# A change to a kernel

A Trainium2 kernel in Tile for eight cores. Each change is traced through the code before it is run; then its result is given, and at the end why.

## The inputs

From the reference program:

~~~python
D_MODEL = 2048
BATCH = 1
SEQ = 512
DEPTH = 1
CONV_WIDTH = D_MODEL // 2
ATTN_WIDTH = D_MODEL - CONV_WIDTH
DIFF_HEAD_DIM = 64
V_HEAD_DIM = 2 * DIFF_HEAD_DIM
N_DIFF_HEADS = ATTN_WIDTH // V_HEAD_DIM
CONV_KERNEL = 31
D_FF = -(-8 * D_MODEL // (3 * 256)) * 256
IN_WIDTH = 2 * CONV_WIDTH + 3 * ATTN_WIDTH
Q_BLOCK = 128
EPS = 1e-6
LN_EPS = 1e-5
kernel_name = "hymba_conformer_conv_diff_attn_swiglu"
_first_inputs = setup_float32
_narrow_inputs = setup_float32
~~~

The reference program's inputs, by name, type and shape, before any split over the cores:

~~~text
x: bfloat16 [1, 512, 2048]
norm1_g: bfloat16 [1, 2048]
w_in: bfloat16 [1, 2048, 5120]
conv_w: bfloat16 [1, 31, 1024]
conv_b: bfloat16 [1, 1024]
conv_ln_g: bfloat16 [1, 1024]
conv_ln_b: bfloat16 [1, 1024]
lam_q1: bfloat16 [1, 64]
lam_k1: bfloat16 [1, 64]
lam_q2: bfloat16 [1, 64]
lam_k2: bfloat16 [1, 64]
subln_g: bfloat16 [1, 128]
w_out: bfloat16 [1, 2048, 2048]
norm2_g: bfloat16 [1, 2048]
w_gate: bfloat16 [1, 2048, 5632]
w_up: bfloat16 [1, 2048, 5632]
w_down: bfloat16 [1, 5632, 2048]
final_g: bfloat16 [2048]
~~~

## The kernel

This version passes the check below.

~~~python
import numpy as np
import ml_dtypes
import concourse.bass as bass
import concourse.tile as tile
from concourse import mybir
BF = mybir.dt.bfloat16
F32 = mybir.dt.float32
AF = mybir.ActivationFunctionType
OP = mybir.AluOpType
AX = mybir.AxisListType
MESH = ("core_a", "core_b", "hbm")
GROUPS = [list(range(8))]
EPS = 1e-6
LN_EPS = 1e-5
def input_shard_spec():
    return {
        "conv_w": (None, None, MESH),
        "conv_b": (None, MESH),
        "conv_ln_g": (None, MESH),
        "conv_ln_b": (None, MESH),
        "norm2_g": (None, MESH),
        "w_out": (None, None, MESH),
        "w_gate": (None, None, MESH),
        "w_up": (None, None, MESH),
        "w_down": (None, MESH, None),
    }
def _constants():
    p = np.arange(128)
    ident = np.eye(128, dtype=np.float32)
    mask = np.where(p[None, :] <= p[:, None], 0.0, -1e30).astype(np.float32)
    sel = np.zeros((128, 8, 128), np.float32)
    for r in range(8):
        for t in range(16):
            for g in range(8):
                sel[16 * r + t, g, 8 * t + g] = 1.0
    rep = np.zeros((128, 128), np.float32)
    for g in range(8):
        rep[g, g::8] = 1.0
    grp = (p[:, None] // 8 == p[None, :] // 8).astype(np.float32) / 2048
    selb = np.zeros((128, 4, 128), np.float32)
    for i in range(4):
        selb[i, i] = 1.0
        selb[4 + i, i] = 1.0
    small = np.concatenate([ident, mask, rep, selb.reshape(128, 512)], 1).astype(ml_dtypes.bfloat16)
    return small, sel.reshape(128, 1024).astype(ml_dtypes.bfloat16), grp
def kernel(tc, ins, outs):
    nc = tc.nc
    V, A, PE, PO, SP = nc.vector, nc.scalar, nc.tensor, nc.gpsimd, nc.sync
    out = outs[0]
    c_small, c_sel, c_grp = _constants()
    d_small = nc.inline_tensor(c_small, name="c_small")
    d_sel = nc.inline_tensor(c_sel, name="c_sel")
    d_grp = nc.inline_tensor(c_grp, name="c_grp")
    with (
        tc.sbuf_pool(name="w", bufs=1) as wp,
        tc.sbuf_pool(name="o1", bufs=1) as o1,
        tc.sbuf_pool(name="o2", bufs=1) as o2,
        tc.sbuf_pool(name="o3", bufs=1) as o3,
        tc.sbuf_pool(name="o4", bufs=1) as o4,
        tc.sbuf_pool(name="o5", bufs=1) as o5,
        tc.sbuf_pool(name="s", bufs=1) as sp,
        tc.sbuf_pool(name="r", bufs=2) as rp,
        tc.psum_pool(name="acc", bufs=4) as pacc,
        tc.psum_pool(name="tp", bufs=2) as ptp,
        tc.psum_pool(name="sc", bufs=2) as psc,
    ):
        pid = SP.partition_id()
        pidv = V.partition_id()
        w_in = o2.tile([128, 16, 5, 128], BF, name="w_in", offset=0)
        w_out = wp.tile([128, 16, 256], BF, name="w_out")
        w_g = wp.tile([128, 16, 2, 704], BF, name="w_g")
        w_m = wp.tile([128, 16, 2, 64], BF, name="w_m")
        xt = o1.tile([128, 2, 2048], BF, name="xt", offset=0)
        xown = wp.tile([128, 4, 256], BF, name="xown")
        small = wp.tile([128, 3, 128], BF, name="small")
        selb = wp.tile([8, 4, 128], BF, name="selb")
        sel = wp.tile([128, 8, 128], BF, name="sel")
        grp = wp.tile([128, 128], F32, name="grp")
        vecs = wp.tile([6, 128], BF, name="vecs")
        vecw = wp.tile([31, 128], BF, name="vecw")
        vec1 = wp.tile([16, 128], BF, name="vec1")
        lamv = wp.tile([1, 4, 64], BF, name="lamv")
        fg8 = wp.tile([8, 256], BF, name="fg8")
        ident, maskt, rep = small[:, 0, :], small[:, 1, :], small[:, 2, :]
        x = ins["x"]
        win_v = ins["w_in"][0, :, :].rearrange("(t p) (j c) -> p t j c", p=128, j=5)
        A.dma_start(out=small[:, 0, :], in_=d_small[:, 0:128])
        A.dma_start(out=vec1[:], in_=ins["norm1_g"][:, :].flatten().rearrange("(a b) -> a b", b=128))
        A.dma_start(out=xt[:, 1, :], in_=x[0, 128:256, :])
        A.dma_start(out=vecw[:], in_=ins["conv_w"][0, :, :])
        for t in range(1):
            for c in range(2):
                SP.dma_start(out=xt[:, t, 1024 * c:1024 * c + 1024], in_=x[0, t * 128:(t + 1) * 128, 1024 * c:1024 * c + 1024])
        row = 0
        for nm, n, eng in (("norm2_g", 2, PO), ("conv_b", 1, PO), ("conv_ln_g", 1, PO), ("conv_ln_b", 1, PO), ("subln_g", 1, PO)):
            eng.dma_start(out=vecs[row:row + n, :], in_=ins[nm][:, :].flatten().rearrange("(a b) -> a b", b=128))
            row += n
        PO.dma_start(out=selb[:].rearrange("p a b -> p (a b)"), in_=d_small[0:8, 384:896])
        PO.dma_start(out=small[:, 1:3, :].rearrange("p a b -> p (a b)"), in_=d_small[:, 128:384])
        for i, nm in enumerate(("lam_q1", "lam_k1", "lam_q2", "lam_k2")):
            PO.dma_start(out=lamv[:, i, :], in_=ins[nm][:, :])
        def load_in(js, n):
            for k in range(0, 16, n):
                for j in range(js.start, js.stop):
                    SP.dma_start(out=w_in[:, k:k + n, j, :], in_=win_v[:, k:k + n, j, bass.ds(pid * 128, 128)])
        xown_v = x[0, :, :].rearrange("(t p) c -> p t c", p=128)
        SP.dma_start(out=xown[:, 2:4, :], in_=xown_v[:, 2:4, bass.ds(pid * 256, 256)])
        load_in(slice(0, 2), 4)
        load_in(slice(2, 4), 4)
        load_in(slice(4, 5), 4)
        def load_late():
            PO.memset(w_out[0:1, 0, 0:2], 0.0)
            SP.dma_start(out=w_out[:], in_=ins["w_out"][0, :, :].rearrange("(t p) c -> p t c", p=128))
            SP.dma_start(out=xown[:, 0:2, :], in_=xown_v[:, 0:2, bass.ds(pid * 256, 256)])
            load_gu(0, [0])
            load_gu(1, [0])
        def load_misc():
            PO.memset(sel[0:1, 0, 0:2], 0.0)
            PO.memset(grp[0:1, 0:2], 0.0)
            SP.dma_start(out=fg8[:], in_=ins["final_g"][:].rearrange("(a b) -> a b", b=256))
            SP.dma_start(out=sel[:].rearrange("p a b -> p (a b)"), in_=d_sel[:, :])
            SP.dma_start(out=grp[:], in_=d_grp[:, :])
        def load_gu(q, js, gate=True):
            for j in js:
                nm = ("w_gate", "w_up")[j]
                if gate:
                    PO.memset(w_g[0:1, 4 * q, j, 0:2], 0.0)
                SP.dma_start(out=w_g[:, 4 * q:4 * q + 4, j, :],
                             in_=ins[nm][0, 512 * q:512 * q + 512, :].rearrange("(t p) c -> p t c", p=128))
        xT = o1.tile([128, 16, 256], BF, name="xT", offset=16384)
        xTb = o1.tile([128, 8, 2, 256], BF, name="xTb", offset=24576)
        xTv = [xT[:], xTb[:].rearrange("p a b c -> p (a b) c")]
        xTo = sp.tile([128, 2, 256], BF, name="xTo")
        ss_src = sp.tile([128, 2], F32, name="ss_src")
        ss_dst = sp.tile([128, 8, 2], F32, name="ss_dst")
        g1o = sp.tile([128, 2], F32, name="g1o")
        junko = sp.tile([128, 256], BF, name="junko")
        junk = o3.tile([128, 2048], BF, name="junk", offset=0)
        ssx = sp.tile([128, 4], F32, name="ssx")
        rsx = sp.tile([128, 4], F32, name="rsx")
        sv = sp.tile([128, 53], F32, name="sv")
        g1, g2, conv_b, ln_g, ln_b, subg, cw = (sv[:, 0:16], sv[:, 16:18], sv[:, 18:19], sv[:, 19:20],
                                                sv[:, 20:21], sv[:, 21:22], sv[:, 22:53])
        cwh = sp.tile([128, 31], F32, name="cwh")
        lnh = sp.tile([128, 2], F32, name="lnh")
        sub8 = sp.tile([128, 1], F32, name="sub8")
        diag = sp.tile([128, 31, 128], BF, name="diag")
        ones = sp.tile([128, 128], BF, name="ones")
        lams = sp.tile([128, 2], F32, name="lams")
        nlam = sp.tile([128, 1], F32, name="nlam")
        fg = sp.tile([128, 256], F32, name="fg")
        hpad = sp.tile([128, 542], BF, name="hpad")
        qT = sp.tile([128, 512], BF, name="qT")
        kT = sp.tile([128, 512], BF, name="kT")
        vt = sp.tile([128, 4, 128], BF, name="vt")
        H = range(2)
        mixT = [[o4.tile([128, 8, 256], BF, name=f"mixT{h}{i}", offset=8192 * h + 4096 * i) for i in range(2)] for h in H]
        hT = [o5.tile([128, 8, 2, 256], BF, name=f"hT{h}", offset=8192 * h) for h in H]
        st_src = [sp.tile([128, 4], F32, name=f"st_src{h}") for h in H]
        st_dst = [sp.tile([128, 8, 4], F32, name=f"st_dst{h}") for h in H]
        xs_src = [sp.tile([128, 2], F32, name=f"xs_src{h}") for h in H]
        xs_dst = [sp.tile([128, 8, 2], F32, name=f"xs_dst{h}") for h in H]
        avg = sp.tile([128, 2], BF, name="avg")
        mconv = [sp.tile([128, 256], BF, name=f"mconv{h}") for h in H]
        mattn = [sp.tile([128, 256], BF, name="mattn")] * 2
        hown = [sp.tile([128, 2, 256], BF, name=f"hown{h}") for h in H]
        fin_src = {}
        V.memset(ones[:], 1.0)
        V.memset(avg[:, 0:1], 1.0 / 1024)
        V.memset(avg[:, 1:2], 1.0 / 2048)
        V.memset(hpad[:, 0:30], 0.0)
        nhalf = sp.tile([128, 4], F32, name="nhalf")
        V.memset(nhalf[:], -0.5)
        def pw(o, i):
            PO.tensor_tensor(out=o, in0=i, in1=nhalf[:, 0:i.shape[1]], op=OP.pow)
        hl = sp.tile([128, 8], BF, name="hl")
        hlx = sp.tile([128, 8], BF, name="hlx")
        V.memset(hlx[:], 0.0)
        def tpf(name):
            return ptp.tile([128, 512], F32, name=name, tag="tp")
        def acc(name):
            return pacc.tile([128, 512], F32, name=name, tag="acc")
        def tps():
            return ptp.tile([128, 1024], BF, name="tpb", tag="tp")
        def scb(name):
            return psc.tile([128, 512], F32, name=name, tag="sc")
        def prep_g1():
            p = tps()
            PE.transpose(p[:, 0:16], vec1[:], ident[0:16, 0:16])
            V.tensor_copy(out=sv[:, 0:16], in_=p[:, 0:16])
        def prep_cw():
            p = tps()
            PE.transpose(p[:, 0:31], vecw[:], ident[0:31, 0:31])
            V.tensor_copy(out=sv[:, 22:53], in_=p[:, 0:31])
            V.tensor_scalar(out=cwh[:], in0=cw, scalar1=0.5, scalar2=None, op0=OP.mult)
        def prep_vec():
            p = tps()
            PE.transpose(p[:, 0:6], vecs[:], ident[0:6, 0:6])
            V.tensor_copy(out=sv[:, 16:22], in_=p[:, 0:6])
            V.tensor_scalar(out=lnh[:], in0=sv[:, 19:21], scalar1=0.5, scalar2=None, op0=OP.mult)
            V.tensor_scalar(out=sub8[:], in0=subg, scalar1=0.8, scalar2=None, op0=OP.mult)
        def prep_lam():
            pl = tpf("pl")
            PE.matmul(pl[:, 0:256], lhsT=ones[0:1, :], rhs=lamv[:].rearrange("p a b -> p (a b)"), start=True, stop=True)
            lsb = rp.tile([128, 4, 64], F32, name="lsb", tag="f32", bufs=6)
            V.tensor_copy(out=lsb[:].rearrange("p a b -> p (a b)"), in_=pl[:, 0:256])
            lamt = rp.tile([128, 4, 64], F32, name="lamt", tag="f32", bufs=6)[:, 0:2, :]
            for i in range(2):
                V.tensor_tensor(out=lamt[:, i, :], in0=lsb[:, 2 * i, :], in1=lsb[:, 2 * i + 1, :], op=OP.mult)
            V.reduce_sum(out=lams[:], in_=lamt, axis=AX.X)
            le = rp.tile([128, 2], F32, name="le")
            A.activation(out=le[:], in_=lams[:], func=AF.Exp)
            lst["le"] = le
        def prep_nlam():
            le = lst["le"]
            V.tensor_tensor(out=nlam[:], in0=le[:, 1:2], in1=le[:, 0:1], op=OP.subtract)
            V.tensor_scalar(out=nlam[:], in0=nlam[:], scalar1=-0.2, scalar2=None, op0=OP.add)
        def prep_fg():
            pf = tpf("pf")
            PE.matmul(pf[:, 0:256], lhsT=rep[0:8, :], rhs=fg8[:], start=True, stop=True)
            A.copy(out=fg[:], in_=pf[:, 0:256])
        def prep_diag(js, eng):
            for j in js:
                eng.tensor_scalar(out=diag[:, j, :], in0=ident, scalar1=cw[:, j:j + 1], scalar2=0.5, op0=OP.mult, op1=OP.mult)
        def hilo(v, n, hl):
            V.tensor_copy(out=hl[:, 0:n], in_=v)
            V.tensor_tensor(out=hl[:, 4:4 + n], in0=v, in1=hl[:, 0:n], op=OP.subtract)
        def hl_row(hl):
            p = tps()
            PE.transpose(p[0:8, 0:128], hl[:], ident)
            row = rp.tile([8, 128], BF, name="row")
            A.copy(out=row[:], in_=p[0:8, 0:128])
            return row
        def bcast(ps, row, n):
            for i in range(n):
                PE.matmul(ps[:, 128 * i:128 * i + 128], lhsT=selb[:, i, :], rhs=row[:], start=True, stop=True)
        def norm_x(t):
            A.activation(out=junk[:], in_=xt[:, t, :], func=AF.Square, accum_out=ssx[:, t:t + 1])
        def rs_x(h):
            v = rsx[:, 2 * h:2 * h + 2]
            if h == 1:
                V.reduce_sum(out=ssx[:, 2:4], in_=ss_dst[:].rearrange("p r f -> p f r"), axis=AX.X)
            V.tensor_scalar(out=v, in0=ssx[:, 2 * h:2 * h + 2], scalar1=1.0 / 2048, scalar2=EPS, op0=OP.mult, op1=OP.add)
            pw(v, v)
        def rs_xb(h):
            rs_xhl(h)
            rs_xrow()
        def rs_xhl(h):
            hilo(rsx[:, 2 * h:2 * h + 2], 2, hlx)
        def rs_xrow():
            lst["x"] = hl_row(hlx)
        def rs_x2(h):
            ps = tpf("prx")
            bcast(ps, lst["x"], 2)
            A.copy(out=rsb[:, 256 * h:256 * h + 256], in_=ps[:, 0:256])
        def xpose(t, hf):
            xpose_cp(t, hf, xpose_pe(t, hf))
        def xpose_pe(t, hf):
            p = pacc.tile([128, 1024], BF, name="xp", tag="acc")
            pv = p[:].rearrange("p (k t) -> p k t", k=8)
            for i in range(8):
                kt = 8 * hf + i
                PE.transpose(pv[:, i, :], xt[:, t, 128 * kt:128 * kt + 128], ident)
            return pv
        def xpose_cp(t, hf, pv):
            ks = slice(8 * hf, 8 * hf + 8)
            V.tensor_tensor(out=xT[:, ks, 128 * t:128 * t + 128], in0=pv,
                            in1=g1[:, ks].unsqueeze(2).to_broadcast([128, 8, 128]), op=OP.mult)
        def own_x():
            p = tps()
            for t in range(2):
                for ct in range(2):
                    PE.transpose(p[:, 256 * ct + 128 * t:256 * ct + 128 * t + 128], xown[:, 2 + t, 128 * ct:128 * ct + 128], ident)
            V.tensor_copy(out=g1o[:], in_=sv[:, bass.ds(pidv * 2, 2)])
            for ct in range(2):
                V.tensor_scalar(out=xTo[:, ct, :], in0=p[:, 256 * ct:256 * ct + 256], scalar1=g1o[:, ct:ct + 1], scalar2=None, op0=OP.mult)
            for t in range(2):
                A.activation(out=junko[:], in_=xown[:, 2 + t, :], func=AF.Square, accum_out=ss_src[:, t:t + 1])
        def own_send(cc, sem):
            inc = cc.remote_dma_broadcast_einops(xTb[:].rearrange("p a b c -> p a (b c)"), xTo[:].rearrange("p b c -> p (b c)"),
                                                 remote_sem=sem, repeat="R p f -> S p R f")
            inc += cc.remote_dma_broadcast_einops(ss_dst[:], ss_src[:], remote_sem=sem, repeat="R p f -> S p R f")
            cc.wait_inc(sem, inc, acquire=[xTb[:], ss_dst[:]])
        def in_mm(h, kt, js):
            for j in js:
                if j < 4:
                    bank, o = inp[h][j // 2], 256 * (j % 2)
                    PE.matmul(bank[:, o:o + 256], lhsT=w_in[:, kt, j, :], rhs=xTv[h][:, kt, :],
                              start=kt == 0 and j % 2 == 0, stop=kt == 15, skip_group_check=True)
                else:
                    for t in range(2):
                        ts = slice(128 * t, 128 * t + 128)
                        PE.matmul(inp[h][2][:, 128 * t:128 * t + 128], lhsT=xTv[h][:, kt, ts], rhs=w_in[:, kt, 4, :],
                                  start=kt == 0 and t == 0, stop=kt == 15, skip_group_check=True)
        def fin_ag(h):
            p = inp[h][0]
            hs = slice(256 * h, 256 * h + 256)
            gs = rp.tile([128, 256], F32, name="gs", tag="f32", bufs=6)
            V.tensor_tensor(out=gs[:], in0=p[:, 256:512], in1=rsb[:, hs], op=OP.mult)
            th = rp.tile([128, 256], F32, name="th", tag="f32", bufs=6)
            A.activation(out=th[:], in_=gs[:], func=AF.Tanh, scale=0.5)
            ar = rp.tile([128, 256], F32, name="ar", tag="f32", bufs=6)
            V.tensor_tensor(out=ar[:], in0=p[:, 0:256], in1=rsb[:, hs], op=OP.mult)
            V.scalar_tensor_tensor(out=hpad[:, 30 + 256 * h:286 + 256 * h], in0=th[:], scalar=1.0, in1=ar[:],
                                   op0=OP.add, op1=OP.mult)
        def fin_qk(h):
            hs = slice(256 * h, 256 * h + 256)
            for j, dst in enumerate((qT, kT)):
                V.tensor_tensor(out=dst[:, hs], in0=inp[h][1][:, 256 * j:256 * j + 256], in1=rsb[:, hs], op=OP.mult)
        def fin_v(h):
            for t in range(2):
                g = 2 * h + t
                A.activation(out=vt[:, g, :], in_=inp[h][2][:, 128 * t:128 * t + 128], func=AF.Copy, scale=rsx[:, g:g + 1])
        inp = {}
        cst = {}
        lst = {}
        NPE = (23, 15)
        side = {}
        def conv_dve(h, lo, hi):
            if lo == NPE[h]:
                side[h] = [rp.tile([128, 256], F32, name=f"cd{i}", bufs=1) for i in range(2)]
            for j in range(lo, hi):
                cd = side[h][(j - NPE[h]) % 2]
                src = hpad[:, j + 256 * h:j + 256 * h + 256]
                if j == NPE[h]:
                    V.tensor_scalar(out=cd[:], in0=src, scalar1=cwh[:, j:j + 1], scalar2=conv_b, op0=OP.mult, op1=OP.add)
                elif j == NPE[h] + 1:
                    V.tensor_scalar(out=cd[:], in0=src, scalar1=cwh[:, j:j + 1], scalar2=None, op0=OP.mult)
                else:
                    V.scalar_tensor_tensor(out=cd[:], in0=src, scalar=cwh[:, j:j + 1], in1=cd[:], op0=OP.mult, op1=OP.add)
            if hi == 31:
                a, b = side[h]
                V.tensor_tensor(out=a[:], in0=a[:], in1=b[:], op=OP.add)
        def conv(h, lo, hi):
            if lo == 0:
                cst[h] = acc("pc")
            pc = cst[h]
            for j in range(lo, hi):
                PE.matmul(pc[:, 0:256], lhsT=diag[:, j, :], rhs=hpad[:, j + 256 * h:j + 256 * h + 256],
                          start=j == 0, stop=j == NPE[h] - 1)
        def conv_evac(h):
            pc = cst[h]
            c32 = rp.tile([128, 256], F32, name="c32", tag="f32", bufs=6)
            c16 = [rp.tile([128, 256], BF, name=f"c16{i}", bufs=1) for i in range(2)]
            if h in side:
                V.tensor_tensor(out=c32[:], in0=side[h][0][:], in1=pc[:, 0:256], op=OP.add)
                A.activation(out=c16[1][:], in_=c32[:], func=AF.Square)
                A.copy(out=c16[0][:], in_=c32[:])
            else:
                A.activation(out=c16[1][:], in_=pc[:, 0:256], func=AF.Square, bias=conv_b)
                A.activation(out=c16[0][:], in_=pc[:, 0:256], func=AF.Identity, bias=conv_b)
                A.activation(out=c32[:], in_=pc[:, 0:256], func=AF.Identity, bias=conv_b)
            cst[h] = (c32, c16, pc)
        def conv_stats(h, cc, sem):
            c32, c16, pc = cst[h]
            ps = tpf("pst")
            for i in range(2):
                for t in range(2):
                    PE.matmul(ps[:, 2 * i + t:2 * i + t + 1], lhsT=c16[i][:, 128 * t:128 * t + 128], rhs=avg[:, 0:1], start=True, stop=True)
            V.tensor_copy(out=st_src[h][:], in_=ps[:, 0:4])
            inc = cc.remote_dma_broadcast_einops(st_dst[h][:], st_src[h][:], remote_sem=sem, repeat="R p f -> S p R f")
            cc.wait_inc(sem, inc, acquire=[st_dst[h][:]])
        def conv_ln_a(h):
            tk = rp.tile([128, 4], F32, name="tk")
            m2 = rp.tile([128, 2], F32, name="m2")
            V.reduce_sum(out=tk[:], in_=st_dst[h][:].rearrange("p r f -> p f r"), axis=AX.X)
            V.tensor_tensor(out=m2[:], in0=tk[:, 0:2], in1=tk[:, 0:2], op=OP.mult)
            V.tensor_tensor(out=m2[:], in0=tk[:, 2:4], in1=m2[:], op=OP.subtract)
            V.tensor_scalar(out=m2[:], in0=m2[:], scalar1=0.0, scalar2=LN_EPS, op0=OP.max, op1=OP.add)
            pw(tk[:, 2:4], m2[:])
            lst[h] = tk
        def conv_ln_b(h):
            tk = lst[h]
            V.scalar_tensor_tensor(out=tk[:, 0:2], in0=tk[:, 0:2], scalar=-1.0, in1=tk[:, 2:4], op0=OP.mult, op1=OP.mult)
            hilo(tk[:], 4, hl)
        def conv_ln_t(h):
            lst["row"] = hl_row(hl)
        def conv_ln_c(h):
            c32, c16, pc = cst[h]
            ps = tpf("pst3")
            bcast(ps, lst["row"], 4)
            d = rp.tile([128, 256], F32, name="d", tag="f32", bufs=6)
            V.tensor_tensor(out=d[:], in0=ps[:, 256:512], in1=c32[:], op=OP.mult)
            V.tensor_tensor(out=d[:], in0=ps[:, 0:256], in1=d[:], op=OP.add)
            V.tensor_scalar(out=d[:], in0=d[:], scalar1=lnh[:, 0:1], scalar2=lnh[:, 1:2], op0=OP.mult, op1=OP.add)
            lst[h] = d
        def conv_ln_d(h, cc, sem):
            d = lst[h]
            t2 = rp.tile([128, 256], F32, name="t2", tag="f32", bufs=6)
            A.activation(out=t2[:], in_=d[:], func=AF.Tanh)
            V.scalar_tensor_tensor(out=mconv[h][:], in0=t2[:], scalar=1.0, in1=d[:], op0=OP.add, op1=OP.mult)
            inc = cc.remote_dma_broadcast_einops(mixT[h][0][:], mconv[h][:], remote_sem=sem, repeat="R p f -> S p R f")
            cc.wait_inc(sem, inc, acquire=[mixT[h][0][:]])
        ast = {}
        def scores(qt):
            scores_mm(qt)
            scores_sm(qt)
        def scores_mm(qt):
            n = 128 * (qt + 1)
            ps = [acc("s0"), acc("s1")] if qt != 2 else [scb("s0"), scb("s1")]
            for c in range(2):
                r = slice(64 * c, 64 * c + 64)
                PE.matmul(ps[c][:, 0:n], lhsT=qT[r, 128 * qt:128 * qt + 128], rhs=kT[r, 0:n], start=True, stop=False)
            for c in range(2):
                PE.matmul(ps[c][:, n - 128:n], lhsT=ident, rhs=maskt, start=False, stop=True)
            ast[qt] = ps
        def scores_sm(qt):
            ps = ast[qt]
            n = 128 * (qt + 1)
            mx = rp.tile([128, 2], F32, name="mx")
            pr = rp.tile([128, 2, 512], BF, name="pr")
            ssum = rp.tile([128, 2], F32, name="ssum")
            rc = rp.tile([128, 2], F32, name="rc")
            for c in range(2):
                V.reduce_max(out=mx[:, c:c + 1], in_=ps[c][:, 0:n], axis=AX.X)
            V.tensor_scalar(out=mx[:], in0=mx[:], scalar1=-0.125, scalar2=None, op0=OP.mult)
            for c in range(2):
                A.activation(out=pr[:, c, 0:n], in_=ps[c][:, 0:n], func=AF.Exp, bias=mx[:, c:c + 1], scale=0.125,
                             accum_out=ssum[:, c:c + 1])
            ast[qt] = (pr, rc, ssum)
        def probs(qt):
            n = 128 * (qt + 1)
            pr, rc, ssum = ast[qt]
            dgp = rp.tile([128, 128], BF, name="dgp")
            V.reciprocal(out=rc[:], in_=ssum[:])
            V.scalar_tensor_tensor(out=rc[:, 1:2], in0=rc[:, 1:2], scalar=ssum[:, 0:1], in1=nlam[:], op0=OP.mult, op1=OP.mult)
            V.tensor_scalar(out=dgp[:], in0=ident, scalar1=rc[:, 1:2], scalar2=None, op0=OP.mult)
            ast[qt] = (pr, rc, dgp)
        def pT(qt):
            pr, rc, dgp = ast[qt]
            n = qt + 1
            p = tpf("paT")
            for b in range(n):
                bs = slice(128 * b, 128 * b + 128)
                PE.matmul(p[:, bs], lhsT=pr[:, 0, bs], rhs=ident, start=True, stop=False)
                PE.matmul(p[:, bs], lhsT=pr[:, 1, bs], rhs=dgp[:], start=False, stop=True)
            aT = rp.tile([128, 4, 128], BF, name="aT")
            A.copy(out=aT[:, 0:n, :].rearrange("p a b -> p (a b)"), in_=p[:, 0:128 * n])
            ast[qt] = (aT, rc)
        def pv(qt):
            aT, rc = ast[qt]
            n = qt + 1
            if qt % 2 == 0:
                ast["po"] = scb("po")
            po = ast["po"][:, 128 * (qt % 2):128 * (qt % 2) + 128]
            for b in range(n):
                PE.matmul(po, lhsT=aT[:, b, :], rhs=vt[:, b, :], start=b == 0, stop=b == n - 1)
            if qt % 2 == 0:
                ast["so"] = rp.tile([128, 2], F32, name="so")
            so = ast["so"][:, qt % 2:qt % 2 + 1]
            jo = rp.tile([128, 128], BF, name="jo")
            on = rp.tile([128, 128], BF, name="on")
            A.activation(out=jo[:], in_=po, func=AF.Square, scale=rc[:, 0:1], accum_out=so)
            ast[qt] = (po, so, on, rc)
        def pv_rs(h):
            so = ast["so"]
            V.tensor_scalar(out=so[:], in0=so[:], scalar1=1.0 / 128, scalar2=EPS, op0=OP.mult, op1=OP.add)
            pw(so[:], so[:])
        def pvn(qt):
            po, so, on, rc = ast[qt]
            V.tensor_scalar(out=on[:], in0=po, scalar1=so, scalar2=rc[:, 0:1], op0=OP.mult, op1=OP.mult)
            ast[qt] = on
        def oT(qt):
            p = tps()
            PE.transpose(p[:, 0:128], ast[qt][:], ident)
            h, q = qt // 2, qt % 2
            V.tensor_scalar(out=mattn[h][:, 128 * q:128 * q + 128], in0=p[:, 0:128], scalar1=sub8[:], scalar2=None, op0=OP.mult)
        def attn_send(h, cc, sem):
            inc = cc.remote_dma_broadcast_einops(mixT[h][1][:], mattn[h][:], remote_sem=sem, repeat="R p f -> S p R f")
            cc.wait_inc(sem, inc, acquire=[mixT[h][1][:]])
        rst = {}
        xst = {}
        def out_proj(h, part, first):
            if first:
                rst[h] = [acc("pout"), acc("pout")]
            for ct in range(2):
                ps = rst[h][ct]
                if first:
                    for t in range(2):
                        PE.matmul(ps[:, 128 * t:128 * t + 128], lhsT=xown[:, 2 * h + t, 128 * ct:128 * ct + 128], rhs=ident,
                                  start=t == 0, stop=False, skip_group_check=True)
                for kt in range(8 * part, 8 * part + 8):
                    PE.matmul(ps[:, 0:256], lhsT=w_out[:, kt, 128 * ct:128 * ct + 128], rhs=mixT[h][part][:, kt - 8 * part, :],
                              start=False, stop=not first and kt % 8 == 7, skip_group_check=True)
        def x2_evac(h):
            pss = rst[h]
            x2 = rp.tile([128, 2, 256], BF, name="x2", bufs=1)
            sq = rp.tile([128, 2, 256], BF, name="sq", bufs=1)
            V.tensor_scalar(out=hown[h][:, 0, :], in0=pss[0][:, 0:256], scalar1=g2[:, 0:1], scalar2=None, op0=OP.mult)
            A.activation(out=hown[h][:, 1, :], in_=pss[1][:, 0:256], func=AF.Copy, scale=g2[:, 1:2])
            for ct in range(2):
                A.activation(out=sq[:, ct, :], in_=pss[ct][:, 0:256], func=AF.Square)
            for ct in range(2):
                V.tensor_copy(out=x2[:, ct, :], in_=pss[ct][:, 0:256])
            xst[h] = (x2, sq)
        def x2_send(h, cc, sem):
            xst["inc"] = cc.remote_dma_broadcast_einops(hT[h][:].rearrange("p a b c -> p a (b c)"),
                                                 hown[h][:].rearrange("p b c -> p (b c)"),
                                                 remote_sem=sem, repeat="R p f -> S p R f")
        def x2_stats(h, cc, sem):
            x2, sq = xst[h]
            inc = xst["inc"]
            ps = tpf("pxs")
            for t in range(2):
                for ct in range(2):
                    PE.matmul(ps[:, t:t + 1], lhsT=sq[:, ct, 128 * t:128 * t + 128], rhs=avg[:, 1:2], start=ct == 0, stop=ct == 1)
            A.copy(out=xs_src[h][:], in_=ps[:, 0:2])
            inc += cc.remote_dma_broadcast_einops(xs_dst[h][:], xs_src[h][:], remote_sem=sem, repeat="R p f -> S p R f")
            cc.wait_inc(sem, inc, acquire=[hT[h][:], xs_dst[h][:]])
        def x2_tok(h):
            x2, sq = xst[h]
            p = tps()
            for t in range(2):
                for ct in range(2):
                    PE.transpose(p[:, 256 * t + 128 * ct:256 * t + 128 * ct + 128], x2[:, ct, 128 * t:128 * t + 128], ident)
            V.tensor_copy(out=x2tok[:, 2 * h:2 * h + 2, :].rearrange("p a b -> p (a b)"), in_=p[:, 0:512])
        def x2_rs(h):
            tk = rp.tile([128, 2], F32, name="tkx")
            V.reduce_sum(out=tk[:], in_=xs_dst[h][:].rearrange("p r f -> p f r"), axis=AX.X)
            V.tensor_scalar(out=tk[:], in0=tk[:], scalar1=EPS, scalar2=None, op0=OP.add)
            pw(tk[:], tk[:])
            rst[h] = tk
        def x2_rs_b(h):
            x2_rs_hl(h)
            x2_rs_row()
        def x2_rs_hl(h):
            hilo(rst[h][:], 2, hlx)
        def x2_rs_row():
            xst["row"] = hl_row(hlx)
        def x2_rs_c(h):
            row = xst["row"]
            ps = tpf("pxr2")
            bcast(ps, row, 2)
            rs = rp.tile([128, 256], F32, name="rs")
            A.copy(out=rs[:], in_=ps[:, 0:256])
            rst[h] = rs
        gst = {}
        def gu(h, c):
            gu_mm(h, c)
            gu_ev(h, c)
        def gu_mm(h, c, js=H, ks=range(16)):
            hv = hT[h][:].rearrange("p a b c -> p (a b) c")
            if 0 in js and 0 in ks:
                gst[h, c] = acc("pgu")
            ps = gst[h, c]
            if c < 5:
                for j in js:
                    for kt in range(16):
                        PE.matmul(ps[:, 256 * j:256 * j + 256], lhsT=w_g[:, kt, j, 128 * c:128 * c + 128], rhs=hv[:, kt, :],
                                  start=kt == 0, stop=kt == 15)
            else:
                for kt in ks:
                    PE.matmul(ps[:, 0:256], lhsT=w_m[:, kt, :, :].rearrange("p a b -> p (a b)"), rhs=hv[:, kt, :], start=kt == 0, stop=kt == 15)
        def gu_t(t, c):
            h, o = t // 2, 128 * (t % 2)
            hv = hT[h][:].rearrange("p a b c -> p (a b) c")
            ps = acc("pgt")
            for j in range(2):
                for kt in range(16):
                    PE.matmul(ps[:, 128 * j:128 * j + 128], lhsT=w_g[:, kt, j, 128 * c:128 * c + 128], rhs=hv[:, kt, o:o + 128],
                              start=kt == 0, stop=kt == 15)
            rsl = rst[h][:, o:o + 128]
            gp, tg, up = (rp.tile([128, 256], F32, name=nm, tag="f32", bufs=6)[:, 0:128] for nm in ("gp", "tg", "up"))
            V.tensor_tensor(out=gp, in0=ps[:, 0:128], in1=rsl, op=OP.mult)
            A.activation(out=tg, in_=gp, func=AF.Tanh, scale=0.5)
            V.scalar_tensor_tensor(out=up, in0=ps[:, 128:256], scalar=0.5, in1=rsl, op0=OP.mult, op1=OP.mult)
            V.scalar_tensor_tensor(out=gp, in0=tg, scalar=1.0, in1=gp, op0=OP.add, op1=OP.mult)
            V.tensor_tensor(out=act[:, c, 128 * t:128 * t + 128], in0=gp, in1=up, op=OP.mult)
        def gu_ev(h, c):
            rs = rst[h]
            hs = slice(256 * h, 256 * h + 256)
            ps = gst[h, c]
            if c < 5:
                n, gsl, usl = 128, ps[:, 0:256], ps[:, 256:512]
                rsl = rs[:]
            else:
                n, gsl, usl = 64, ps[0:64, 0:256], ps[64:128, 0:256]
                rsl = rs[64:128, :]
            gp = rp.tile([128, 256], F32, name="gp", tag="f32", bufs=6)
            tg = rp.tile([128, 256], F32, name="tg", tag="f32", bufs=6)
            up = rp.tile([128, 256], F32, name="up", tag="f32", bufs=6)
            V.tensor_tensor(out=gp[0:n, :], in0=gsl, in1=rs[0:n, :], op=OP.mult)
            A.activation(out=tg[0:n, :], in_=gp[0:n, :], func=AF.Tanh, scale=0.5)
            if c < 5:
                V.scalar_tensor_tensor(out=up[:], in0=usl, scalar=0.5, in1=rsl, op0=OP.mult, op1=OP.mult)
            else:
                up2 = rp.tile([128, 256], F32, name="up2", bufs=1)
                V.scalar_tensor_tensor(out=up2[64:128, :], in0=usl, scalar=0.5, in1=rsl, op0=OP.mult, op1=OP.mult)
                A.copy(out=up[0:64, :], in_=up2[64:128, :])
            V.scalar_tensor_tensor(out=gp[0:n, :], in0=tg[0:n, :], scalar=1.0, in1=gp[0:n, :], op0=OP.add, op1=OP.mult)
            PO.tensor_tensor(out=act[0:n, c, hs], in0=gp[0:n, :], in1=up[0:n, :], op=OP.mult)
            if c == 5:
                A.copy(out=act[64:128, c, hs], in_=act[0:64, c, hs])
        def down(t, a, mid=None):
            ts = slice(128 * t, 128 * t + 128)
            pss = [acc("pd"), acc("pd")]
            last5 = t == 0 and a == 0
            def five():
                for b in range(2):
                    PE.matmul(pss[b][:], lhsT=act[64 * b:64 * b + 64, 5, ts], rhs=w_d5[64 * b:64 * b + 64, a, :],
                              start=not last5, stop=last5)
            if not last5:
                five()
            order = [(b, kt) for b in range(2) for kt in range(5)]
            if a == 0:
                order = [(b, kt) for b in range(2) for kt in range(4)] + [(0, 4), (1, 4)]
            for b, kt in order:
                q = 2 * a + b
                PE.matmul(pss[b][:], lhsT=act[:, kt, ts], rhs=w_d[:, kt, 512 * q:512 * q + 512],
                          start=last5 and kt == 0, stop=not last5 and kt == 4)
            if last5:
                five()
            for b in range(2):
                q = 2 * a + b
                o = part[t][:, 512 * q:512 * q + 512]
                if t == 3:
                    V.tensor_tensor(out=o, in0=pss[b][:], in1=zpad[:, 512 * q:512 * q + 512], op=OP.add)
                elif b == 0:
                    A.copy(out=o, in_=pss[b][:])
                else:
                    V.tensor_copy(out=o, in_=pss[b][:])
                if mid is not None and b == 0:
                    mid()
            if t < 3 and a == 1:
                dst = part[t][:, bass.ds(pidv * 256, 256)]
                V.tensor_tensor(out=dst, in0=dst, in1=x2tok[:, t, :], op=OP.add)
        def rs_send(t, cc, sem):
            inc = cc.remote_dma_broadcast_einops(rec[t][:], part[t][:], remote_sem=sem, rearrange="R (S t) (g c) -> S (t g) R c",
                                                 sizes=dict(g=8))
            cc.wait_inc(sem, inc, acquire=[rec[t][:]])
        NG = (4, 2, 2)
        NO = (0, 4, 6)
        def rs_part(a, cc, sem):
            inc = cc.remote_dma_broadcast_einops(rech[a][:], part[3][:, 256 * NO[a]:256 * (NO[a] + NG[a])], remote_sem=sem,
                                                 rearrange="R (S t) c -> S (R t) c")
            cc.wait_inc(sem, inc, acquire=[rech[a][:]])
        fst = {}
        def fin_tot(t):
            tot = rp.tile([128, 256], F32, name="tot")
            fst[t] = tot
            return tot
        def fin_sum(t, hs=H):
            tot = fst[t] if t in fst else fin_tot(t)
            for h in hs:
                cs = slice(128 * h, 128 * h + 128)
                V.reduce_sum(out=tot[:, cs], in_=rec[t][:, :, cs].rearrange("p r c -> p c r"), axis=AX.X)
        def fin_part(a):
            if a == 0:
                fst[3] = scb("pfin")
            for g in range(NG[a]):
                PE.matmul(fst[3][:, 0:256], lhsT=sel[:, NO[a] + g, :], rhs=rech[a][:, 256 * g:256 * g + 256],
                          start=a == 0 and g == 0, stop=a == 2 and g == 1)
        def fin_norm(t):
            fs = rp.tile([128, 1], F32, name="fs")
            fj = rp.tile([128, 256], BF, name="fj")
            src = fst[t][:, 0:256]
            A.activation(out=fj[:], in_=src, func=AF.Square, accum_out=fs[:])
            fst[t] = (src, fs)
        def fin_rs(t):
            src, fs = fst[t]
            fr = rp.tile([128, 1], F32, name="fr")
            p2 = scb("pfs")
            PE.matmul(p2[:, 0:1], lhsT=grp[:], rhs=fs[:], start=True, stop=True)
            V.tensor_scalar(out=fr[:], in0=p2[:, 0:1], scalar1=EPS, scalar2=None, op0=OP.add)
            pw(fr[:], fr[:])
            return fr
        def fin_scale(t):
            src, fs = fst[t]
            fr = fin_rs(t)
            fin_src[t] = rp.tile([128, 256], BF, name="fin_src")
            V.scalar_tensor_tensor(out=fin_src[t][:], in0=src, scalar=fr[:], in1=fg[:], op0=OP.mult, op1=OP.mult)
        def fin_out(t, a, b):
            SP.dma_start(out=out[0, 128 * t:128 * t + 128, :].rearrange("(r t) (g c) -> (t g) r c", r=8, g=8)[:, a:b, :],
                         in_=fin[t][:, a:b, :])
        def fin_send(ts, cc, sem):
            inc = 0
            for t in ts:
                inc += cc.remote_dma_broadcast_einops(fin[t][:], fin_src[t][:], remote_sem=sem, repeat="R p f -> S p R f")
            cc.wait_inc(sem, inc, acquire=[fin[t][:] for t in ts])
            for t in ts:
                fin_out(t, 0, 8)
        def fin_late(t, cc, sy, sr):
            src = fst[t][:, 0:256]
            y = rp.tile([128, 256], BF, name="fin_src")
            V.tensor_tensor(out=y[:], in0=src, in1=fg[:], op=OP.mult)
            inc = cc.remote_dma_broadcast_einops(yall[:], y[:], remote_sem=sy, repeat="R p f -> S p R f")
            cc.wait_inc(sy, inc, acquire=[yall[:]])
            fin_norm(t)
            fr = fin_rs(t)
            inc = cc.remote_dma_broadcast_einops(frall[:], fr[:], remote_sem=sr, repeat="R p f -> S p R f")
            cc.wait_inc(sr, inc, acquire=[frall[:]])
            for h in range(2):
                for r in range(4 * h, 4 * h + 4):
                    if r % 4 == 3:
                        A.activation(out=fin[t][:, r, :], in_=yall[:, r, :], func=AF.Copy, scale=frall[:, r, :])
                    else:
                        V.tensor_scalar(out=fin[t][:, r, :], in0=yall[:, r, :], scalar1=frall[:, r, :], scalar2=None, op0=OP.mult)
                fin_out(t, 4 * h, 4 * h + 4)
        E = mybir.EngineType
        with tc.manual_schedule(engines={E.PE, E.DVE, E.Activation, E.Pool}):
            outs1 = [b[:] for h in H for b in (*mixT[h], hT[h], st_dst[h], xs_dst[h])] + [xTb[:], ss_dst[:]]
            with tc.collective(replica_groups=GROUPS, shared_outs=outs1, sems=9) as cc:
                S = cc.sems
                def dummies(n):
                    w = tpf("warm")
                    for _ in range(n):
                        PE.matmul(w[:, 0:128], lhsT=ones[:], rhs=ones[:], start=True, stop=True)
                dummies(24)
                xp = [xpose_pe(0, 0)]
                prep_g1()
                xp.append(xpose_pe(0, 1))
                xpose_cp(0, 0, xp[0])
                xpose_cp(0, 1, xp[1])
                prep_cw()
                norm_x(0)
                dummies(12)
                xpose(1, 0)
                xpose(1, 1)
                norm_x(1)
                dummies(16)
                rsb = o3.tile([128, 512], F32, name="rsb", offset=4096)
                inp1 = [scb("pvA"), acc("pagA"), acc("pqkA")]
                inp[0] = (inp1[1], inp1[2], inp1[0])
                ga, qk, vv = (0, 1), (2, 3), (4,)
                prep_diag(range(4), PO)
                rs_x(0)
                prep_diag(range(4, 16), PO)
                prep_diag(range(16, 20), V)
                inp1 = [scb("pagB"), None, None]
                inp[1] = inp1
                for kt in range(16):
                    in_mm(0, kt, ga)
                    if kt == 5:
                        own_x()
                    if kt == 9:
                        rs_xb(0)
                        own_send(cc, S[8])
                        prep_diag(range(20, 23), V)
                        prep_vec()
                    if kt == 11:
                        prep_lam()
                    if kt == 13:
                        rs_x2(0)
                fin_ag(0)
                for kt in range(6):
                    in_mm(0, kt, qk)
                conv_dve(0, 23, 31)
                prep_nlam()
                conv(0, 0, 23)
                conv_evac(0)
                for kt in range(6, 14):
                    in_mm(0, kt, qk)
                conv_stats(0, cc, S[0])
                load_late()
                for kt in range(14, 16):
                    in_mm(0, kt, qk)
                fin_qk(0)
                rs_x(1)
                for kt in range(4):
                    in_mm(1, kt, ga)
                scores_mm(0)
                scores_mm(1)
                conv_ln_a(0)
                rs_xhl(1)
                scores_sm(0)
                for kt in range(4, 8):
                    in_mm(1, kt, ga)
                rs_xrow()
                conv_ln_b(0)
                for kt in range(8, 12):
                    in_mm(1, kt, ga)
                conv_ln_t(0)
                scores_sm(1)
                rs_x2(1)
                probs(0)
                for kt in range(12, 15):
                    in_mm(1, kt, ga)
                conv_ln_c(0)
                for kt in range(15, 16):
                    in_mm(1, kt, ga)
                for kt in range(2):
                    in_mm(0, kt, vv)
                pT(0)
                probs(1)
                for kt in range(2, 10):
                    in_mm(0, kt, vv)
                conv_ln_d(0, cc, S[1])
                fin_ag(1)
                pT(1)
                for kt in range(10, 16):
                    in_mm(0, kt, vv)
                fin_v(0)
                inp1[1] = acc("pqkB")
                for kt in range(2):
                    in_mm(1, kt, qk)
                pv(0)
                pv(1)
                conv_dve(1, 15, 16)
                pv_rs(0)
                conv_dve(1, 16, 18)
                for kt in range(2, 9):
                    in_mm(1, kt, qk)
                pvn(0)
                pvn(1)
                oT(0)
                oT(1)
                attn_send(0, cc, S[2])
                load_gu(2, [0])
                load_gu(3, [0])
                conv_dve(1, 18, 27)
                for kt in range(9, 13):
                    in_mm(1, kt, qk)
                out_proj(0, 0, True)
                out_proj(0, 1, False)
                x2_evac(0)
                x2_send(0, cc, S[3])
                for kt in range(13, 16):
                    in_mm(1, kt, qk)
                fin_qk(1)
                conv_dve(1, 27, 31)
                inp1[2] = scb("pvB")
                for kt in range(6):
                    in_mm(1, kt, (4,))
                x2_stats(0, cc, S[3])
                for q in range(4):
                    load_gu(q, [1])
                load_misc()
                for kt in range(6, 16):
                    in_mm(1, kt, (4,))
                fin_v(1)
                act = o3.tile([128, 6, 512], BF, name="act", offset=0)
                x2tok = o3.tile([128, 4, 256], BF, name="x2tok", offset=6144)
                part = [o2.tile([128, 2048], BF, name=f"part{t}", offset=4096 * t) for t in range(4)]
                zpad = o2.tile([128, 2048], BF, name="zpad", offset=16384)
                w_d = o1.tile([128, 5, 2048], BF, name="w_d", offset=0)
                w_d5 = o1.tile([128, 2, 512], BF, name="w_d5", offset=20480)
                conv(1, 0, 6)
                x2_rs(0)
                scores(2)
                x2_rs_hl(0)
                conv(1, 6, 10)
                scores(3)
                conv(1, 10, 12)
                prep_fg()
                x2_rs_row()
                probs(2)
                conv(1, 12, 15)
                conv_evac(1)
                probs(3)
                gu_mm(0, 0, [0])
                x2_rs_c(0)
                pT(2)
                conv_stats(1, cc, S[4])
                gu_mm(0, 0, [1])
                pT(3)
                pv(2)
                conv_ln_a(1)
                gu_ev(0, 0)
                gu_mm(0, 1, [0])
                pv(3)
                conv_ln_b(1)
                pv_rs(1)
                conv_ln_t(1)
                gu_mm(0, 1, [1])
                conv_ln_c(1)
                pvn(2)
                pvn(3)
                gu_mm(0, 2, [0])
                oT(2)
                oT(3)
                attn_send(1, cc, S[6])
                conv_ln_d(1, cc, S[5])
                gu_ev(0, 1)
                gu_mm(0, 2, [1])
                PO.memset(w_d[0:1, 0:5, 0:2], 0.0)
                PO.memset(w_d5[0:1, 0, 0:2], 0.0)
                PO.memset(w_d5[64:65, 0, 0:2], 0.0)
                SP.dma_start(out=w_d[:, 0:3, :], in_=ins["w_down"][0, 0:384, :].rearrange("(t p) c -> p t c", p=128))
                SP.dma_start(out=w_d[:, 3:5, :], in_=ins["w_down"][0, 384:640, :].rearrange("(t p) c -> p t c", p=128))
                wd5 = ins["w_down"][0, 640:704, :].rearrange("p (a b c) -> b p a c", a=2, b=2)
                for b in range(2):
                    SP.dma_start(out=w_d5[64 * b:64 * b + 64, :, :], in_=wd5[b])
                x2_tok(0)
                V.memset(zpad[:], 0.0)
                gu_ev(0, 2)
                gu(0, 3)
                out_proj(1, 0, True)
                out_proj(1, 1, False)
                x2_evac(1)
                x2_send(1, cc, S[7])
                for q in range(4):
                    for j in range(2):
                        PO.tensor_copy(out=w_m[:, 4 * q:4 * q + 4, j, :], in_=w_g[:, 4 * q:4 * q + 4, j, 640:704])
                gu_mm(0, 4, [0])
                x2_stats(1, cc, S[7])
                x2_tok(1)
                gu_mm(0, 4, [1])
                x2_rs(1)
                gu_ev(0, 4)
                gu_mm(0, 5)
                x2_rs_hl(1)
                gu_mm(1, 5, ks=range(8))
                x2_rs_row()
                gu_ev(0, 5)
                V.tensor_copy(out=zpad[:, bass.ds(pidv * 256, 256)], in_=x2tok[:, 3, :])
            rec = [o4.tile([128, 8, 256], BF, name=f"rec{t}", offset=4096 * t) for t in range(3)]
            rech = [o4.tile([128, 256 * NG[a]], BF, name=f"rech{a}", offset=12288 + 512 * NO[a]) for a in range(3)]
            fin = [o1.tile([128, 8, 256], BF, name=f"fin{t}", offset=24576 + 4096 * t) for t in range(2)]
            fin += [o5.tile([128, 8, 256], BF, name=f"fin{t}", offset=8192 * (t - 2)) for t in range(2, 4)]
            yall = o5.tile([128, 8, 256], BF, name="yall", offset=4096)
            frall = sp.tile([128, 8, 1], F32, name="frall")
            outs2 = [b[:] for b in rec + rech + fin[0:3] + [yall, frall]]
            with tc.collective(replica_groups=GROUPS, shared_outs=outs2, sems=10) as cc:
                S = cc.sems
                gu_mm(1, 5, ks=range(8, 16))
                x2_rs_c(1)
                gu_ev(1, 5)
                down(0, 0)
                down(0, 1)
                rs_send(0, cc, S[0])
                down(1, 0)
                down(1, 1)
                rs_send(1, cc, S[1])
                fin_sum(0)
                fin_norm(0)
                gu(1, 0)
                fin_scale(0)
                gu_t(2, 1)
                fin_sum(1)
                fin_norm(1)
                gu_t(2, 2)
                gu_t(2, 3)
                gu_t(2, 4)
                fin_scale(1)
                down(2, 0)
                down(2, 1)
                rs_send(2, cc, S[2])
                fin_send([0, 1], cc, S[5])
                gu_t(3, 1)
                fin_sum(2)
                fin_norm(2)
                gu_t(3, 2)
                gu_t(3, 3)
                fin_scale(2)
                fin_send([2], cc, S[6])
                gu_t(3, 4)
                down(3, 0)
                rs_part(0, cc, S[3])
                down(3, 1, lambda: rs_part(1, cc, S[4]))
                rs_part(2, cc, S[9])
                fin_part(0)
                fin_part(1)
                fin_part(2)
                fin_late(3, cc, S[7], S[8])
~~~

## The check

Each version is built for the chip and then run in the instruction-level simulator with its race detector on. The run must end, and the outputs must be finite and agree with the reference within bounds. A version can fail by a data race, a semaphore race, a deadlock, NaN or inf, wrong values, a read of memory that it has not written, or a refusal by the build. The simulator fills memory that was never written with NaN and refuses most reads of bytes that still belong to an earlier tile. Tile gives a tile its slot at its first write; tiles of one tag take their slots in the order in which the code first writes them, while other ready work may be reordered; a deadlock over slots is found when the kernel is built.

## Change 1, to the kernel above

~~~diff
--- before.py
+++ after.py
@@ -785,6 +785,7 @@
                 for kt in range(2, 10):
                     in_mm(0, kt, vv)
                 conv_ln_d(0, cc, S[1])
+                load_gu(2, [0])
                 fin_ag(1)
                 pT(1)
                 for kt in range(10, 16):
@@ -805,8 +806,8 @@
                 oT(0)
                 oT(1)
                 attn_send(0, cc, S[2])
-                load_gu(2, [0])
                 load_gu(3, [0])
+                load_gu(0, [1])
                 conv_dve(1, 18, 27)
                 for kt in range(9, 13):
                     in_mm(1, kt, qk)
@@ -822,9 +823,8 @@
                 for kt in range(6):
                     in_mm(1, kt, (4,))
                 x2_stats(0, cc, S[3])
-                for q in range(4):
+                for q in range(1, 4):
                     load_gu(q, [1])
-                load_misc()
                 for kt in range(6, 16):
                     in_mm(1, kt, (4,))
                 fin_v(1)
@@ -848,30 +848,31 @@
                 conv_evac(1)
                 probs(3)
                 gu_mm(0, 0, [0])
-                x2_rs_c(0)
                 pT(2)
                 conv_stats(1, cc, S[4])
-                gu_mm(0, 0, [1])
+                load_misc()
+                gu_mm(0, 1, [0])
+                x2_rs_c(0)
                 pT(3)
                 pv(2)
                 conv_ln_a(1)
+                gu_mm(0, 2, [0])
+                conv_ln_b(1)
+                pv(3)
+                conv_ln_t(1)
+                pv_rs(1)
+                gu_mm(0, 0, [1])
                 gu_ev(0, 0)
-                gu_mm(0, 1, [0])
-                pv(3)
-                conv_ln_b(1)
-                pv_rs(1)
-                conv_ln_t(1)
+                conv_ln_c(1)
                 gu_mm(0, 1, [1])
-                conv_ln_c(1)
                 pvn(2)
                 pvn(3)
-                gu_mm(0, 2, [0])
+                gu_ev(0, 1)
+                gu_mm(0, 2, [1])
                 oT(2)
                 oT(3)
                 attn_send(1, cc, S[6])
                 conv_ln_d(1, cc, S[5])
-                gu_ev(0, 1)
-                gu_mm(0, 2, [1])
                 PO.memset(w_d[0:1, 0:5, 0:2], 0.0)
                 PO.memset(w_d5[0:1, 0, 0:2], 0.0)
                 PO.memset(w_d5[64:65, 0, 0:2], 0.0)
~~~

### Trace

1. Hunks in order.
- Hunk 1: adds `load_gu(2, [0])` after `conv_ln_d(0, cc, S[1])`; touches `w_g[:, 8:12, 0, :]`, one Pool memset, one SP load.
- Hunk 2: removes that call after `attn_send(0, ...)`, keeps `load_gu(3, [0])`, adds `load_gu(0, [1])`.
- Hunk 3: the loop over `load_gu(q, [1])` becomes `range(1, 4)`; `load_misc()` (writers of `fg8`, `sel`, `grp`) leaves this place.
- Hunk 4: `load_misc()` goes after `conv_stats(1, cc, S[4])`; `x2_rs_c(0)` goes later; the j=0 and j=1 halves of `gu_mm(0, 0..2)` are spread; `pv(3)`, `pv_rs(1)`, `gu_ev(0, 0)`, `gu_ev(0, 1)` and `conv_ln_c(1)` are reordered. Tags `acc`, `tp`, `sc`, `f32`, `row`, `rs`.

2. Hunks 1 and 2: is every part of `w_g` still loaded once? For j=0, q=0 and 1 come from `load_late`, q=2 from the new place, q=3 from the kept line. For j=1, q=0 comes from the new line and q=1, 2, 3 from the loop. That is eight disjoint regions. Each memset hits `w_g[0:1, 4 * q, j, 0:2]`, inside the region its own load then overwrites, so the load depends on its own memset only. The first reader of j=0 is `gu_mm(0, 0, [0])` and of j=1 `gu_mm(0, 0, [1])`, both later in the code. Coverage is complete.

3. Does the moved Pool work stall anything? The memsets read nothing. On Pool they stand among `pw` calls whose inputs come from earlier code, so no wait points forward.

4. PSUM `acc`, 4 slots. From `conv(1, 0, 6)` the order is pc, s0, s1 (from `scores(3)`; `scores(2)` takes `sc`), pgu(0,0), pgu(0,1), pgu(0,2). pgu(0,1) and pgu(0,2) take slots that pc, s0 or s1 leave: pc is last read in `conv_evac(1)`, s0 and s1 by the Exp in `scores_sm(3)`. Both reads stand earlier. `gu(0, 3)` takes the one of these three that is left, and the two `pout` tiles follow `gu_ev(0, 0)` and `gu_ev(0, 1)`. No slot wait closes a cycle.

5. Splitting the halves: `gu_mm(0, 0, [1])` starts with `start=kt == 0` in the bank where columns 0:256 are finished. The Trainium skill's PSUM page says first_mm clears bits, not data, so the finished half survives and is read as it stands. The pgu banks are distinct, so no open group is cut.

6. Tag `f32`, 6 slots: c32, gp0, tg0, up0, d, gp1, then tg1 in a slot that one of the first four leaves. The last reader of c32 is the first product in `conv_ln_c(1)`, which now stands before `gu_ev(0, 1)`. gp0, tg0 and up0 are last read in `gu_ev(0, 0)`, also earlier, so up1 and t2 get slots too; `d` is kept until `conv_ln_d(1)` and is not overtaken. Closed.

7. `x2_rs_c(0)` reads `xst["row"]`, written by `x2_rs_row()` earlier; the next `row` tile is that of `conv_ln_t(1)`, later. It sets `rst[0] = rs` before `gu_ev(0, 0)` reads `rst[h]`. `pv_rs(1)` comes after both `pv(2)` and `pv(3)` and before `pvn(2)`. In order.

8. `load_misc()`: who reads its three tiles, and where? `sel` is read in `fin_part` and `grp` in `fin_rs`, both in the second collective, far later. `fg8` is read in `prep_fg`: `PE.matmul(pf[:, 0:256], lhsT=rep[0:8, :], rhs=fg8[:], ...)`. Its only writer is `SP.dma_start(out=fg8[:], in_=ins["final_g"]...)` inside `load_misc`.

9. Where does `prep_fg()` stand? The unchanged lines read `conv(1, 10, 12)`, `prep_fg()`, `x2_rs_row()`, `probs(2)`, `conv(1, 12, 15)`, `conv_evac(1)`, `probs(3)`. Then come the changed lines: `gu_mm(0, 0, [0])`, `pT(2)`, `conv_stats(1, ...)`, `load_misc()`. No hunk moves `prep_fg()`. Before the change the load stood ahead of it, after `x2_stats(0, ...)`; now it stands behind.

10. Can the load still run first? Dependencies follow traced order: the matmul reads `fg8` with no earlier write, so it has no producer to wait for, and the later DMA becomes a write after that read. At the matmul the [8, 256] bytes of `fg8` were never written, and the tile has no first write to give it a slot. Nothing else writes `fg8`: unlike `sel` and `grp`, it has no gate memset.

11. Weighing: loads, banks and slots of the other moves hold. The read of `fg8` ahead of its only write is certain on every schedule. It should be met as a read of unwritten memory; left unstopped it would put NaN into `fg` and then the output. Whether the builder itself objects first is not shown in the printed lines. The forecast is a failure by the read before write in `prep_fg`.

Verdict before the run: it reads memory that it has not written, or goes out of bounds (chance of passing: 3 in 100).

### Result

The version read memory that it had not written, or went out of bounds.

~~~text
concourse.bass_interp.WorkerFailure: Worker process crashed during simulation: 1 (exit code 1), 2 (exit code 1), 3 (exit code 1), 4 (exit code 1), 5 (exit code 1), 6 (exit code 1), 7 (exit code 1), 8 (exit code 1)
Worker 1 raised RuntimeError: Attempt to read data for sbuf tensor fg8_145 (id: 20) accessed memory that's uninitialized
(The other workers' errors are in this exception's `raised`, and on stderr.)
~~~

## Trying a fix

Steps 8 to 10 found it: the message's `fg8_145` (id: 20) is the `fg8` tile that `prep_fg()` reads before `load_misc()` fills it, on all eight workers. Moving `prep_fg()` behind the load keeps `load_misc()` late; `fg` is first needed in `fin_scale(0)`.

~~~diff
--- before.py
+++ after.py
@@ -842,5 +842,4 @@
                 scores(3)
                 conv(1, 10, 12)
-                prep_fg()
                 x2_rs_row()
                 probs(2)
@@ -883,4 +882,5 @@
                     SP.dma_start(out=w_d5[64 * b:64 * b + 64, :, :], in_=wd5[b])
                 x2_tok(0)
+                prep_fg()
                 V.memset(zpad[:], 0.0)
                 gu_ev(0, 2)
~~~

The matmul now depends on the `fg8` load, and `fg` is still written before its readers in the second collective. `pf` takes a `tp` slot whose previous tile has its last reader earlier in the code, so the two slots cannot close a cycle. The `w_d` memsets and loads also stand earlier. The remaining risk is a second fault in the reordered blocks hidden by this crash; the slots traced for them held. Chance of passing: 91 in 100.

The patched version passed the check.

The run confirms the patch as a cure: the `fg8` matmul is traced behind its load, and `load_misc()` stays at its late place. It did not run on a chip. Nothing of the change is given up; `prep_fg()` leaves its old place among the `conv(1, ...)` calls. Directly behind `load_misc()` would be another place by the code. The result prints worker 1's error only: for the other seven it shows the crash, not the `fg8` read.

## Why change 1 failed

The deciding rule, that a read waits only for writes traced before it, comes from Tile's dependency tracking. In the kernel before the change, `load_misc()` stood after `x2_stats(0, cc, S[3])`, ahead of `prep_fg()`, and that protected the read.

The changed version was not run on a chip. By the code its output would be harmed there: the matmul would take whatever SBUF held, and `fin_scale` and `fin_late` multiply the output by `fg`.

The trace in hindsight. The forecast was right. Steps 8 to 10 decided it, and they hold.

Step 11 left open whether the builder would object first; the result settles that, since the kernel was built and the simulator reported the uninitialized read. The trace named no second fault, and its clean findings on `w_g`, the `acc` slots and the `f32` slots fit the patched version, which keeps those moves and passed.

To carry over. When a change moves a write to a later place, alone or inside a helper, list every tile written there and look for its readers in traced order, including readers in unchanged lines between the old place and the new.
